# One transformer encoder step: attention, pooling, MLP, gated embedding, final normalisation

A Trainium2 kernel in raw Bass, and a series of changes to it. Each change is traced through the code, then its result is given.

Weights stream from DRAM through four `raw` slots on the sync queue; the scalar engine copies each half unit into `w_hi`, the vector engine forms the remainder `w_lo`, and the tensor engine adds three products per tile, mostly into the four one-bank tensors `acc`. The semaphores `lo_done`, `used` and `taken` order the loads, the products and the emptying of the banks, while `hc`, `fa`, `gv` and similar counts pass each chunk between the scalar and vector engines. The last two gate chunks, `LASTS` = 14 and 15, are handled in two token halves of 160, the second half's `w_hi` products in `acc[0]` and `acc[1]`. For each half the squares are summed by `token_sums`, the gpsimd engine takes the inverse root, `spread_root` spreads it over a bank, and `scaled` multiplies nine pieces of `h`. Each multiplication raises `yv`, for which the two store queues wait.

## The inputs

The reference program's inputs, by name, type and shape:

~~~text
x_prompt: float32 [1, 256, 2048]
x_sample: float32 [1, 64, 2048]
cache_k: float32 [1, 1, 128, 4, 64]
cache_v: float32 [1, 1, 128, 4, 64]
state_pool: float32 [1, 1, 15, 1024]
p_prompt: float32 [1, 1, 256, 256]
p_sample: float32 [1, 1, 64, 256]
g_mix: float32 [1, 2048]
w_in: float32 [1, 2048, 6656]
attn_sinks: float32 [1, 16]
w_branch_a: float32 [1, 1024, 2048]
pool_group_w: float32 [1, 4, 256, 256]
pool_scale: float32 [1, 1024]
w_branch_b: float32 [1, 1024, 2048]
w_out: float32 [1, 2048, 2048]
g_mlp: float32 [1, 2048]
w_up: float32 [1, 2048, 8192]
w_down: float32 [1, 8192, 2048]
g_ple: float32 [1, 2048]
w_ple_gate: float32 [1, 2048, 2048]
w_ple_proj: float32 [1, 256, 2048]
g_ple_post: float32 [1, 2048]
g_final: float32 [2048]
~~~

## The kernel

This version passes the check below. Parts that the changes do not touch are left out, as marked.

~~~python
from contextlib import ExitStack, contextmanager
import concourse.bass as bass
from concourse import mybir
ALU = mybir.AluOpType
ACT = mybir.ActivationFunctionType
AX = mybir.AxisListType
F32 = mybir.dt.float32
F32R = mybir.dt.float32r
P = 128
D = 2048
SEQ, DEC = 256, 64
T = DEC + SEQ
CHUNK = 64
HD = 64
NH, NKV = 16, 4
FF = 4 * D
PLE = 256
POOL_W = (16, 8, 4, 2)
HIST = max(POOL_W) - 1
EPS = 1e-6
MASK = -1e30
KD = D // P
KA = KD // 2
KP = PLE // P
NPAIR = NKV * HD // P
QPP = KA // NPAIR
FB = 4
KF = FF // P // FB
TILES = 16
UNIT = TILES * P
HALF = UNIT // 2
RAW = 4
SPLIT = 4
BANKS = 4
AHEAD = 2
SPLIT_AFTER = 4
U_FIRST = 0
U_KV = U_FIRST + 1
U_Q = U_KV + 2 * NPAIR
U_U = U_Q + KA
U_POOL = U_U + KA
U_MIX = U_POOL + 1
MIX = 6
U_OUT = U_MIX + KA * MIX
U_P0 = U_OUT + KD
U_MLP = U_P0 + 1
U_LAST = U_MLP + (FB - 1) * 2 * KF
U_GATE = U_LAST + 2 * KF
UNITS = U_GATE + KD
C_U = U_U - U_KV
C_POOL = C_U + KA
C_MIX = C_POOL + KA
C_OUT = C_MIX + KA * 8
C_P0 = C_OUT + KD
C_MLP = C_P0 + KD // 2
C_LAST = C_MLP + (FB - 1) * 2 * KF
C_GATE = C_LAST + 2 * KF
assert RAW == 4 and not any(c % BANKS for c in (C_U, C_POOL, C_MIX, C_OUT, C_P0, C_MLP, C_LAST, C_GATE))
STORED_FIRST = U_LAST - 1
def stored(u):
    return STORED_FIRST if u == U_FIRST else u - 1 if u < U_LAST else u
KX = 3 * CHUNK + SEQ
NB = T // CHUNK
KEYS = 2 * CHUNK
def window(b):
    return 0 if b == 0 else CHUNK * (b + 1)
PL = 2 * HIST + T
PL_S, PL_P = HIST, 2 * HIST + DEC
GROUPS = [(b, p) for p in range(NPAIR) for b in range(NB)]
NG = len(GROUPS)
STEPS = NG + 3
PAIR = QPP * CHUNK
assert PAIR == QPP // 2 * KEYS and NG % 2 == 0
U_STEP = U_Q + QPP
assert U_STEP + STEPS - 1 == U_POOL
DOUBLINGS = [POOL_W[c * P * len(POOL_W) // (KA * P)].bit_length() - 1 for c in range(KA)]
C_OWN = KA // 2
DOUBLED = [sum(DOUBLINGS[:c + 1]) for c in range(KA)]
@contextmanager
def fours(eng, first, end):
    with eng.Fori(0, (end - first) // 4, 1) as k:
        yield k * 4 + first
PARTS = ((0, T // 2), (T // 2, T))
LASTS = (KD - 2, KD - 1)
NLAST = len(LASTS)
TP = T // 2
NB_LAST = 2
X_PARTS = 8
HALVED = 3
WARM = 8
FIRST_PIECES = (0, HALF // 2, HALF)
SUM_AT = 12
Y_PIECES = ((0, 1), (1, 2), *((c, c + 2) for c in range(2, KD, 2)))
SUM_IN_LAST = 8
def small_ready(eng, used, full, u, n, o):
    if o % 4 == 3:
        eng.wait_ge(used, 2 * u + o // 4 + 1)
    else:
        eng.wait_ge(full, 6 * n + 3 * (o // 4) + o % 4 + 1)
def encoder_step(nc, x, cache_k, cache_v, hist, p_in, weights, gains, post_scale, sinks, alibi,
                 inv_count, ident_in, y, kv_prompt, kv_sample, pool_out):
    ctx = ExitStack()
    with ctx:
        def sb(name, cols, dt=F32, on=ctx):
            return on.enter_context(nc.sbuf_tensor(name, [P, cols], dt))
        def psum(name):
            return ctx.enter_context(nc.psum_tensor(name, [P, 512], F32))
        def sem(name):
            return ctx.enter_context(nc.semaphore(name))
# ... lines 110 to 160 left out
        G_MIX, G_MLP, G_PLE, G_POST, G_FIN = range(5)
        pscale = sb("pscale", KA)
        sink, sink_in = sb("sink", KA), sb("sink_in", 2 * KA)
        def gain(g, c):
            return g_all[:, bass.ds(g * KD + c, 1)]
        def tt(c):
            return bass.ds(c * T, T)
        def duo(t, parity):
            return t[:, parity * T:(parity + 1) * T]
        def x_square(c):
            return duo(tv if c & 2 else sq, c % 2)
        acc = [psum(f"acc{i}") for i in range(BANKS)]
        def both(c, part, inner):
            pair, token = [TP if part else T, 2], [1, TP]
            return bass.AP(acc[LASTS.index(c) if part else c % BANKS], 0,
                           [[512, P], token, pair] if inner else [[512, P], pair, token])
        def half(t, at, part):
            a, z = PARTS[part]
            return t[:, at * T + a:at * T + z]
        sm_ps = ctx.enter_context(nc.psum_tensor("sm_ps", [P, 2 * 512], F32))
# ... lines 181 to 184 left out
        spill = nc.dram_tensor("e_spill", (P, KA * T), F32, kind="Internal").ap()
# ... lines 186 to 244 left out
        uh, ul = sem("uh"), sem("ul")
        gs = sem("gs")
        gv = sem("gv")
        last_sq = sem("last_sq")
        spread = sem("spread")
        yv = sem("yv")
        half_set, last_root = sem("half_set"), sem("last_root")
        part_pre, part_gate = sem("part_pre"), sem("part_gate")
        part_mul, part_sum = sem("part_mul"), sem("part_sum")
        part_sq, part_add = sem("part_sq"), sem("part_add")
        part_out, part_low_in = sem("part_out"), sem("part_low_in")
        y_out_b = sem("y_out_b")
        CONSTS = 16 * (8 + 4 * NPAIR)
        block = ctx.enter_context(nc.Block())
        def y_part(t, part, c, end):
            a, z = PARTS[part]
            return t[:, :].rearrange("p (c t) -> p c t", c=KD)[:, c:end, a:z]
        @block.sync
        def _(sp):
            def load(u, stored_at, slot):
                nc.sync.dma_start(raw[:, slot * UNIT:(slot + 1) * UNIT],
                                  weights[bass.ds(stored_at * P, P), :]).then_inc(raw_in[slot], 16)
            def load_part(u, a, z, done):
                at = stored(u) * P
                nc.sync.dma_start(raw[:, u * UNIT + a:u * UNIT + z], weights[at:at + P, a:z]).then_inc(done, 16)
            def load_x(i):
                n = KD * T // X_PARTS
                nc.sync.dma_start(h[:, i * n:(i + 1) * n], x[:, i * n:(i + 1) * n]).then_inc(x_in[i], 16)
            for a, z, done in zip(FIRST_PIECES, (*FIRST_PIECES[1:], UNIT), (quarter_in, first_in[0], raw_in[0])):
                load_part(U_FIRST, a, z, done)
# ... lines 275 to 284 left out
            for dst, src in ((pscale, post_scale), (icnt, inv_count), (ident, ident_in), (hst, hist)):
                nc.sync.dma_start(dst[:, :], src).then_inc(const_in, 16)
            load(3, stored(3), 3)
            for n in range(4 * NPAIR):
# ... lines 289 to 291 left out
                nc.sync.dma_start(
                    bias[to, (at + side * half) * KEYS:(at + (side + 1) * half) * KEYS].rearrange(
                        "t (c k) -> t c k", c=half),
                    alibi[of, at * KEYS:(at + QPP) * KEYS].rearrange(
                        "t (c o k) -> t c o k", c=half, o=2)[:, :, odd, :]).then_inc(const_in, 16)
            for n in range(4):
                side, odd = divmod(n, 2)
                to, of = (slice(h * CHUNK, (h + 1) * CHUNK) for h in (odd, side))
                nc.sync.dma_start(sink_in[to, side * KA:(side + 1) * KA], sinks[of, :]).then_inc(const_in, 16)
            sp.wait_ge(used, 2)
            load(RAW, stored(RAW), 0)
            for u in range(RAW + 1, 2 * RAW):
                sp.wait_ge(lo_done, 2 * (u - RAW))
                load(u, stored(u), u % RAW)
            sp.wait_ge(ev_dve, KA // 2)
            sp.wait_ge(ev_act, KA // 2)
            nc.sync.dma_start(spill, e_first[:, :]).then_inc(spilled, 16)
            tail_at = U_LAST - (U_LAST - RAW) % RAW
            with fours(sp, 2 * RAW, tail_at) as u:
                for s in range(RAW):
                    sp.wait_ge(lo_done, 2 * u + (2 * s - 2 * RAW))
                    load(u + s, u + (s - 1), s)
            for u in range(tail_at, U_LAST):
                sp.wait_ge(lo_done, 2 * (u - RAW))
                load(u, stored(u), u % RAW)
            with fours(sp, U_LAST, UNITS) as u:
                for s in range(RAW):
                    sp.wait_ge(lo_done, 2 * u + (2 * s - 2 * RAW))
                    load(u + s, u + s, (U_LAST + s) % RAW)
            for i, (c, end) in enumerate(Y_PIECES):
                sp.wait_ge(yv, i + 1)
                nc.sync.dma_start(y_part(y, 0, c, end), y_part(h, 0, c, end)).then_inc(y_out, 16)
            sp.wait_ge(y_out, 16 * len(Y_PIECES))
        @block.gpsimd
        def _(pool):
            nc.gpsimd.memset(odd_sum, 0.0).then_inc(xodd, 1)
            for n in range(KD // 2):
                pool.wait_ge(xs, 2 * n + 2)
                pool.wait_ge(xodd, n + 1)
                nc.gpsimd.tensor_tensor(odd_sum, odd_sum, x_square(2 * n + 1), ALU.add).then_inc(xodd, 1)
            pool.wait_ge(xodd, KD // 2 + 1)
            def embedding_square(n, src, square):
                if n:
                    pool.wait_ge(e_add, n)
                nc.gpsimd.tensor_tensor(square[:, :], src, src, ALU.mult).then_inc(e_s, 1)
                pool.wait_ge(e_s, n + 1)
                nc.gpsimd.tensor_tensor(esum[:, :], esum[:, :], square[:, :], ALU.add).then_inc(e_add, 1)
            pool.wait_ge(ml, 2)
            pool.wait_ge(taken, U_Q - U_KV)
            for c in range(KA):
                if c % 2:
                    pool.wait_ge(ev_act, c // 2 + 1)
                else:
                    pool.wait_ge(ev_dve, c // 2 + 1)
                embedding_square(c, e_first[:, tt(c)], e_sq_first)
            pool.wait_ge(const_in, CONSTS)
            for n in range(4):
                if n:
                    pool.wait_ge(sink_done, n)
                side, odd = divmod(n, 2)
                rows = slice(odd * CHUNK, (odd + 1) * CHUNK)
# ... lines 353 to 356 left out
            def probabilities(g):
                pool.wait_ge(at_r, g + 1)
                pg = prob[:, (g % 3) * QPP * KEYS:(g % 3 + 1) * QPP * KEYS].rearrange("p (c k) -> p c k", c=QPP)
                of = rec[:, g * QPP:(g + 1) * QPP].unsqueeze(2).broadcast_to([P, QPP, KEYS])
                nc.gpsimd.tensor_tensor(pg, pg, of, ALU.mult).then_inc(at_p, 1)
            pool.wait_ge(sink_done, 4)
            for g in range(U_U - U_STEP - 1):
                probabilities(g)
            n = 0
            for c in range(KA):
# ... lines 367 to 370 left out
                src = pline[:, (c % 2) * PL:(c % 2 + 1) * PL]
                pool.wait_ge(line_a, c + 1)
                pool.wait_ge(taken, C_U + c + 1)
                for k in range(DOUBLINGS[c]):
                    s = 1 << k
                    if k == 0 and c >= 2:
                        pool.wait_ge(p_d, 2 * c - 2)
                    if k == 1 and c:
                        pool.wait_ge(p_d, 2 * c)
                    dst = pacc[:, (n % 2) * PL:(n % 2 + 1) * PL]
                    if n:
                        pool.wait_ge(dbl, n)
                    nc.gpsimd.tensor_tensor(dst[:, 2 * s - 1:PL], src[:, 2 * s - 1:PL], src[:, s - 1:PL - s],
                                            ALU.add).then_inc(dbl, 1)
                    n += 1
                    src = dst
                    if k == min(2, DOUBLINGS[c]) - 1 and U_U - U_STEP - 1 + c < NG:
                        probabilities(U_U - U_STEP - 1 + c)
            for c in range(KA):
                pool.wait_ge(taken, C_P0 + c + 1)
                embedding_square(KA + c, e[:, tt(c)], e_sq)
            nc.gpsimd.memset(minus_half[:, :], -0.5).then_inc(half_set, 1)
            pool.wait_ge(half_set, 1)
            for part in range(2):
                cols = slice(part * NB_LAST, (part + 1) * NB_LAST)
                pool.wait_ge(n_var, 5 + part)
                nc.gpsimd.tensor_tensor(last_r[:, cols], last_var[:, cols], minus_half[:, cols],
                                        ALU.pow).then_inc(last_root, 1)
        @block.tensor
        def _(pe):
            def unit(u, parity, chunk, bank, depth, x_hi, x_lo, moving=None, ready=None, inner=False, spare={}):
                for t in range(TILES):
                    o, k = divmod(t, depth)
                    half = t // 8
                    if t % 8 == 0:
                        pe.wait_ge(lo_done, 2 * u + (half - 1))
                    if k == 0 and o not in spare and not (isinstance(chunk, int) and chunk + o < BANKS):
                        pe.wait_ge(taken, chunk + (o - BANKS + 1))
                    if ready:
                        ready(o, k)
                    at = (2 * parity + half) * HALF + (t % 8) * P
                    out = spare.get(o, acc[(bank + o) % BANKS])[:, 0:T]
                    m = moving(o, k) if moving else k
                    nc.tensor.matmul(out, w_hi[:, at:at + P], x_hi[:, m * T:(m + 1) * T], start=k == 0, stop=False)
                    nc.tensor.matmul(out, w_hi[:, at:at + P], x_lo[:, m * T:(m + 1) * T], start=False, stop=False)
                    mm = nc.tensor.matmul(out, w_lo[:, at:at + P], x_hi[:, m * T:(m + 1) * T],
                                          start=False, stop=k == depth - 1)
                    if t % 8 == 7:
                        mm.then_inc(used, 1)
                    elif inner and k == depth - 1:
                        mm.then_inc(full, 1)
            def partition_sum(n, *sources):
                if n >= 2:
                    pe.wait_ge(n_var, n - 1)
                for i, src in enumerate(sources):
                    mm = nc.tensor.matmul(sums[n % 2][:, 0:T], ones[:, :], src,
                                          start=i == 0, stop=i == len(sources) - 1)
                mm.then_inc(n_mm, 1)
            def split_sum(n):
                pe.wait_ge(part_l, n)
                pe.wait_ge(n_var, n - 1)
                for i, part in enumerate((part_hi, part_lo)):
                    mm = nc.tensor.matmul(sums[n % 2][:, 0:T], ones_r[:, :], part[:, :], start=i == 0, stop=i == 1)
                mm.then_inc(n_mm, 1)
            def step(i):
                if 0 <= i - 2 < NG:
# ... lines 437 to 532 left out
            def embed(u, chunk):
                unit(u, u % 2, chunk, 0, KP, p_hi, p_lo, moving=lambda o, k: k,
                     ready=lambda o, k: pe.wait_ge(el, k + 1), inner=True, spare=embed_spare)
            embed(U_P0, C_P0)
            split_sum(1)
            def up_down(u0, c0, n, at, between=None):
                with fours(pe, 0, KF) as i:
                    for s in range(4):
                        unit(i + u0 + s, (at + s) % 2, i + c0 + s, s, KD, xa_hi, xa_lo,
                             ready=(lambda o, k: pe.wait_ge(fl, k + 1)) if s == 0 else None)
                if between:
                    between()
                with fours(pe, 0, KF) as i:
                    for s in range(4):
                        unit(i + u0 + (KF + s), (at + s) % 2, i + c0 + (KF + s), s, KF, xb_hi, xb_lo,
                             ready=(lambda o, k: pe.wait_ge(ul, n + (2 + k + 1))) if s == 0 else None)
            with pe.Fori(0, FB - 1, 1) as b:
                up_down(b * (2 * KF) + U_MLP, b * (2 * KF) + C_MLP, b * KF, U_MLP)
            def embedding_sum():
                split_sum(2)
            up_down(U_LAST, C_LAST, (FB - 1) * KF, U_LAST, embedding_sum)
            def gate(u, s, ready=None):
                unit(u + s, (U_GATE + s) % 2, u + (s + C_GATE - U_GATE), s, KD, xa_hi, xa_lo, ready=ready)
            for s in range(4):
                gate(U_GATE, s, (lambda o, k: pe.wait_ge(fl, KD + k + 1)) if s == 0 else None)
                if s == 0:
                    split_sum(3)
# ... lines 560 to 564 left out
            def low_products(c):
                u = U_GATE + c
                pe.wait_ge(taken, C_GATE + c - BANKS + 1)
                for k in range(KD):
                    side = k // 8
                    if k % 8 == 0:
                        pe.wait_ge(lo_done, 2 * u + (side - 1))
                    at = (2 * (u % 2) + side) * HALF + (k % 8) * P
                    nc.tensor.matmul(acc[c % BANKS][:, 0:T], w_lo[:, at:at + P], xa_hi[:, tt(k)], start=k == 0, stop=False)
            def high_products(c, part, between=None):
                a, z = PARTS[part]
                for k in range(KD):
                    at = (2 * (U_GATE + c) % 4 + k // 8) * HALF + (k % 8) * P
                    if between and k == SUM_IN_LAST:
                        between()
                    if part == 0 and k == 0:
                        bank = acc[c % BANKS]
                        nc.tensor.matmul(bank[:, a:z], w_hi[:, at:at + P], xa_both[:, 0, k, a:z], start=False, stop=False)
                        nc.tensor.matmul(bank[:, T:T + TP], w_hi[:, at:at + P], xa_both[:, 1, k, a:z],
                                         start=False, stop=False)
                        continue
                    mm = nc.tensor.matmul(both(c, part, False), w_hi[:, at:at + P], xa_both[:, :, k, a:z],
                                          start=part == 1 and k == 0, stop=k == KD - 1)
                mm.then_inc(used, 1)
            def fillers(n):
                for i in range(n):
                    nc.tensor.matmul(m_ps[:, :], w_hi[:, 0:P], xa_hi[:, 0:4 * P], start=True, stop=True)
            def token_sums(bank, src, at, first, last):
                for i, new in enumerate((0, TP - P)):
                    mm = nc.tensor.matmul(bank[:, i:i + 1], src[:, at + new:at + new + P], ones[:, 0:1],
                                          start=first and (i == 0 or last), stop=last and (i == 1 or first))
                return mm
            def spread_root(bank, part):
                pe.wait_ge(last_root, part + 1)
                for i, (new, end) in enumerate(((0, P), (P, TP))):
                    col = part * NB_LAST + i
                    mm = nc.tensor.matmul(bank[:, new:end], last_r[:, col:col + 1].broadcast_to([P, P]),
                                          ident[:, P - (end - new):P], start=True, stop=True)
                mm.then_inc(spread, 1)
            def first_sum():
                pe.wait_ge(part_add, NLAST)
                token_sums(m_ps, sumsq, 0, True, True).then_inc(n_mm, 1)
            for c in LASTS:
                low_products(c)
                high_products(c, 0)
            for i, c in enumerate(LASTS):
                pe.wait_ge(taken, C_GATE + LASTS[0] - BANKS + 3 + i)
                high_products(c, 1, first_sum if c == LASTS[-1] else None)
            spread_root(s_ps, 0)
            pe.wait_ge(part_add, 2 * NLAST - 1)
            token_sums(t_ps, sumsq, TP, True, False)
            fillers(3)
            pe.wait_ge(last_sq, 2)
            token_sums(t_ps, sq, LASTS[-1] % 2 * T + TP, False, True).then_inc(n_mm, 1)
            fillers(4)
            spread_root(o_ps, 1)
        @block.scalar
        def _(act):
            def split(u, at, halves=range(2)):
                slot = at % RAW
                for half in halves:
                    in_halves = isinstance(u, int) and u < HALVED
                    if in_halves and half == 0:
                        act.wait_ge(first_in[u], 16)
                    elif half == 0 or in_halves:
                        act.wait_ge(raw_in[slot], rounds(u, at))
                    if not (isinstance(u, int) and u <= AHEAD):
                        act.wait_ge(used, 2 * u + (half - SPLIT + 1))
                    dst = (2 * (at % 2) + half) * HALF
                    src = slot * UNIT + half * HALF
                    nc.scalar.activation(w_hi[:, dst:dst + HALF], raw[:, src:src + HALF],
                                         ACT.Copy).then_inc(hi_done, 1)
            def rounds(u, at):
                return 4 * u + (16 - 4 * (at % RAW))
            def ahead(u, at, halves=range(2)):
                split(u + AHEAD, at + AHEAD, halves)
            def part_high(n, of, done, count):
                act.wait_ge(done, count)
                if n > 1:
                    act.wait_ge(n_mm, n)
                nc.scalar.activation(part_hi[:, :], of[:, :], ACT.Copy).then_inc(part_h, 1)
            def root(n, var, out, cols=T):
                act.wait_ge(n_var, n + 1)
                nc.scalar.activation(out[:, 0:cols], var[:, 0:cols], ACT.Sqrt).then_inc(n_std, 1)
            for k in range(KP):
                nc.scalar.dma_start(p_first[:, tt(k)], p_in[:, tt(k)]).then_inc(p_in_first[k], 16)
            nc.scalar.dma_start(g_all[:, :], gains).then_inc(gains_in, 16)
            act.wait_ge(hc, 2)
            nc.scalar.activation(sg[:, 0:1], ones[:, 0:1], ACT.Sqrt)
            def evict_first(c):
                small_ready(act, used, full, U_FIRST, 0, c)
                nc.scalar.activation(e_first[:, tt(c)], first_bank[c][:, 0:T], ACT.Copy).then_inc(ev_act, 1)
            def high(c):
                if c % 2 == 0:
                    act.wait_ge(x_in[c // 2], 16)
                nc.scalar.activation(xa_hi[:, tt(c)], h[:, tt(c)], ACT.Copy, scale=gain(G_MIX, c)).then_inc(xh, 1)
# ... lines 661 to 716 left out
            def exponents(i):
                if i < NG:
                    act.wait_ge(at_m, i + 1)
                    for c in range(QPP):
                        at = ((i % 3) * QPP + c) * KEYS
                        n = i * QPP + c
                        nc.scalar.activation(prob[:, at:at + KEYS], prob[:, at:at + KEYS], ACT.Exp,
                                             bias=neg[:, n:n + 1], accum_out=rs[:, n:n + 1])
                    mine = slice(i * QPP, (i + 1) * QPP)
                    nc.scalar.activation(es[:, mine], es[:, mine], ACT.Exp).then_inc(at_e, 1)
            act.wait_ge(spilled, 16)
            def pool_high(c):
                act.wait_ge(p_d, 2 * c + 2)
                nc.scalar.activation(d_hi[:, tt(c)], duo(tv, c % 2), ACT.Copy).then_inc(ph, 1)
            def history(c):
                line = pline[:, (c % 2) * PL:(c % 2 + 1) * PL]
                if c >= 2:
                    act.wait_ge(p_d, 2 * (c - 1))
                nc.scalar.activation(line[:, 0:HIST], hst[:, c * HIST:(c + 1) * HIST], ACT.Copy).then_inc(line_a, 1)
# ... lines 736 to 790 left out
            def finish(n, c, g, high, parity):
                square(n, parity)
                nc.scalar.activation(high[:, tt(c)], duo(tv, parity), ACT.Copy, scale=gain(g, c)).then_inc(fh, 1)
                nc.scalar.activation(h[:, tt(c)], duo(tv, parity), ACT.Copy).then_inc(hc, 1)
            def square(n, parity):
                act.wait_ge(fa, n + 1)
                nc.scalar.activation(duo(sq, parity), duo(tv, parity), ACT.Square).then_inc(fs, 1)
            def out_chunks(first, end):
                with fours(act, first, end) as i:
                    for s in range(4):
                        ahead(i + (U_OUT + s), U_OUT + s)
                        act.wait_ge(taken, i + (C_OUT + s + 1))
                        finish(i + s, i + s, G_MLP, xa_hi, s % 2)
# ... lines 804 to 811 left out
            def up(u0, c0, n, at, first=0, end=KF):
                with fours(act, first, end) as i:
                    for s in range(4):
                        ahead(i + u0 + s, at + s)
                        act.wait_ge(taken, i + c0 + (s + 1))
                        act.wait_ge(ul, i + n + (s + 1))
                        nc.scalar.activation(duo(sq, s % 2), duo(tv, s % 2), ACT.Square)
                        nc.scalar.activation(xb_hi[:, bass.ds((i + s) * T, T)], duo(tv, s % 2),
                                             ACT.Square).then_inc(uh, 1)
            with act.Fori(0, FB - 1, 1) as b:
                up(b * (2 * KF) + U_MLP, b * (2 * KF) + C_MLP, b * KF, U_MLP)
# ... lines 823 to 828 left out
            act.wait_ge(ul, 2 + FB * KF)
            def last_down(first, end):
                with fours(act, first, end) as i:
                    for s in range(4):
                        ahead(i + (U_LAST + KF + s), U_LAST + KF + s)
                        act.wait_ge(taken, i + (C_LAST + KF + s + 1))
                        finish(i + (KD + s), i + s, G_PLE, xa_hi, s % 2)
# ... lines 836 to 841 left out
            def gate(n, parity):
                act.wait_ge(taken, n + (C_GATE + 1))
                nc.scalar.activation(duo(tv, parity), duo(tv, parity), ACT.Sigmoid).then_inc(gs, 1)
                act.wait_ge(gv, 3 * n + 3)
                square(n + 2 * KD, parity)
                nc.scalar.activation(h[:, tt(n)], duo(tv, parity), ACT.Copy, scale=gain(G_FIN, n)).then_inc(hc, 1)
            for c in range(4):
                if c:
                    ahead(U_GATE + c, U_GATE + c)
                gate(c, c % 2)
            with fours(act, 4, KD - 4) as i:
                for s in range(4):
                    ahead(i + (U_GATE + s), U_GATE + s)
                    gate(i + s, s % 2)
            for c in range(KD - 4, LASTS[0]):
                ahead(U_GATE + c, U_GATE + c)
                gate(c, c % 2)
            def part_gated(n, c, part):
                act.wait_ge(part_pre, n + 1)
                nc.scalar.activation(half(tv, c % 2, part), half(tv, c % 2, part), ACT.Sigmoid).then_inc(part_gate, 1)
                act.wait_ge(part_sum, n + 1)
                if c != LASTS[-1]:
                    nc.scalar.activation(half(sq, c % 2, part), half(tv, c % 2, part), ACT.Square).then_inc(part_sq, 1)
                nc.scalar.activation(half(h, c, part), half(tv, c % 2, part), ACT.Copy,
                                     scale=gain(G_FIN, c)).then_inc(part_out, 1)
            act.wait_ge(fa, 2 + 2 * KD + LASTS[0])
            n = 0
            for part in range(2):
                for c in LASTS:
                    part_gated(n, c, part)
                    n += 1
            for i, (c, end) in enumerate(Y_PIECES):
                act.wait_ge(yv, len(Y_PIECES) + i + 1)
                nc.scalar.dma_start(y_part(y, 1, c, end), y_part(h, 1, c, end)).then_inc(y_out_b, 16)
            act.wait_ge(y_out_b, 16 * len(Y_PIECES))
        @block.vector
        def _(dve):
            def split(u, at, halves=range(2)):
                for half in halves:
                    dve.wait_ge(hi_done, 2 * u + (half - 1))
                    dst = (2 * (at % 2) + half) * HALF
                    src = (at % RAW) * UNIT + half * HALF
                    nc.vector.tensor_tensor(w_lo[:, dst:dst + HALF], raw[:, src:src + HALF],
                                            w_hi[:, dst:dst + HALF], ALU.subtract).then_inc(lo_done, 1)
            def ahead(u, at, halves=range(2)):
                split(u + AHEAD, at + AHEAD, halves)
            def factor(n, var, out, cols=T):
                inverse_root(n, var, out, cols)
                newton(n, var, out, cols)
            def inverse_root(n, var, out, cols=T):
                dve.wait_ge(n_mm, n + 1)
                nc.vector.tensor_scalar(var[:, 0:cols], sums[n % 2][:, 0:cols], 1.0 / D, EPS,
                                        ALU.mult, ALU.add).then_inc(n_var, 1)
                dve.wait_ge(n_std, n + 1)
                nc.vector.reciprocal(out[:, 0:cols], out[:, 0:cols]).then_inc(n_r, 1)
            def newton(n, var, out, cols=T):
# ... lines 898 to 904 left out
                nc.vector.scalar_tensor_tensor(out=f, in0=v, scalar=1.5, in1=f,
                                               op0=ALU.add, op1=ALU.mult).then_inc(n_r, 1)
                dve.wait_ge(n_r, 4 * n + 4)
            def part_low(n, of):
                dve.wait_ge(part_h, n)
                nc.vector.tensor_tensor(part_lo[:, :], of[:, :], part_hi[:, :], ALU.subtract).then_inc(part_l, 1)
            def clear_sum(n):
                nc.vector.memset(sumsq[:, :], 0.0).then_inc(zero, 1)
                dve.wait_ge(zero, n + 1)
            nc.vector.memset(w_lo[:, 3 * HALF:3 * HALF + 512].bitcast(F32), 0.0).then_inc(warm, 1)
            nc.vector.memset(ones[:, :], 1.0).then_inc(hc, 2)
            dve.wait_ge(hc, 2)
            nc.vector.memset(sumsq[:, :], 0.0).then_inc(fill, 1)
            nc.vector.memset(esum[:, :], 0.0).then_inc(ml, 2)
# ... lines 919 to 924 left out
            def evict_first(c):
                small_ready(dve, used, full, U_FIRST, 0, c)
                nc.vector.tensor_copy(e_first[:, tt(c)], first_bank[c][:, 0:T]).then_inc(ev_dve, 1)
            def low(c):
                dve.wait_ge(xh, c + 1)
                nc.vector.scalar_tensor_tensor(out=xa_lo[:, tt(c)], in0=h[:, tt(c)], scalar=gain(G_MIX, c),
                                               in1=xa_hi[:, tt(c)], op0=ALU.mult, op1=ALU.subtract).then_inc(xl, 1)
# ... lines 932 to 973 left out
            def link(ins):
                small[0] += 1
                ins.then_inc(at_c, 1)
                dve.wait_ge(at_c, small[0])
            def denominators(g):
                if 0 <= g < NG:
                    mine = slice(g * QPP, (g + 1) * QPP)
                    dve.wait_ge(at_e, g + 1)
                    link(nc.vector.tensor_tensor(rs[:, mine], rs[:, mine], es[:, mine], ALU.add))
                    nc.vector.reciprocal(rec[:, mine], rs[:, mine]).then_inc(at_r, 1)
# ... lines 984 to 1059 left out
            def pool_low(c):
                dve.wait_ge(ph, c + 1)
                nc.vector.tensor_tensor(d_lo[:, tt(c)], duo(tv, c % 2), d_hi[:, tt(c)], ALU.subtract).then_inc(pl, 1)
# ... lines 1063 to 1131 left out
            def residual(c, bank, out):
                nc.vector.tensor_tensor(out, h[:, tt(c)], acc[bank][:, 0:T], ALU.add).then_inc(taken, 1)
            def finish(n, c, g, high, low, parity):
                dve.wait_ge(fh, n + 1)
                nc.vector.scalar_tensor_tensor(out=low[:, tt(c)], in0=duo(tv, parity), scalar=gain(g, c),
                                               in1=high[:, tt(c)], op0=ALU.mult, op1=ALU.subtract).then_inc(fl, 1)
                add_square(n, parity)
            def add_square(n, parity):
                dve.wait_ge(fs, n + 1)
                dve.wait_ge(fa, n + 2)
                nc.vector.tensor_tensor(sumsq[:, :], sumsq[:, :], duo(sq, parity), ALU.add).then_inc(fa, 1)
            nc.vector.memset(ones_r[:, :].bitcast(F32), 1.0)
            dve.wait_ge(h_in, 16)
            def out_chunks(first, end):
                with fours(dve, first, end) as i:
                    for s in range(4):
                        c = i + s
                        dve.wait_ge(used, 2 * i + (2 * (U_OUT + s) + 2))
                        dve.wait_ge(hc, c + 1)
                        residual(c, s, duo(tv, s % 2))
                        ahead(i + (U_OUT + s), U_OUT + s)
                        finish(c, c, G_MLP, xa_hi, xa_lo, s % 2)
# ... lines 1154 to 1158 left out
            def embed(u, n):
                for o in range(KD // 2):
                    if o == 2:
                        part_low(1, sumsq)
                    small_ready(dve, used, full, u, 2 + n, o)
                    of = embed_spare.get(o, acc[o % BANKS])
                    nc.vector.tensor_copy(e[:, tt(n * (KD // 2) + o)], of[:, 0:T]).then_inc(taken, 1)
                    if o >= KD // 2 - 2:
                        ahead(u, u, [o - (KD // 2 - 2)])
# ... lines 1168 to 1191 left out
            def last_down(first, end):
                with fours(dve, first, end) as i:
                    for s in range(4):
                        dve.wait_ge(used, 2 * i + (2 * (U_LAST + KF + s) + 2))
                        dve.wait_ge(hc, i + (KD + s + 1))
                        residual(i + s, s, duo(tv, s % 2))
                        ahead(i + (U_LAST + KF + s), U_LAST + KF + s)
                        finish(i + (KD + s), i + s, G_PLE, xa_hi, xa_lo, s % 2)
# ... lines 1200 to 1207 left out
            clear_sum(2)
            def ple_chunk(n, bank, between=None):
                parity = bank % 2
                dve.wait_ge(hc, n + (2 * KD + 1))
                dve.wait_ge(used, 2 * n + (2 * U_GATE + 2))
                nc.vector.tensor_tensor(duo(tv, parity), acc[bank][:, 0:T], r[:, :], ALU.mult).then_inc(taken, 1)
                if between:
                    between()
# ... lines 1216 to 1218 left out
                dve.wait_ge(gs, n + 1)
                nc.vector.tensor_tensor(ple[:, :], ple[:, :], duo(tv, parity), ALU.mult).then_inc(gv, 1)
                dve.wait_ge(gv, 3 * n + 2)
                nc.vector.tensor_tensor(duo(tv, parity), h[:, tt(n)], ple[:, :], ALU.add).then_inc(gv, 1)
                add_square(n + 2 * KD, parity)
            dve.wait_ge(e_back, 16)
            for c in range(4):
                ple_chunk(c, c, (lambda: ahead(U_GATE + c, U_GATE + c)) if c else None)
            with fours(dve, 4, KD - 4) as i:
                for s in range(4):
                    ple_chunk(i + s, s, lambda: ahead(i + (U_GATE + s), U_GATE + s))
            for c in range(KD - 4, LASTS[0]):
                ple_chunk(c, c % BANKS, lambda: ahead(U_GATE + c, U_GATE + c))
            for i, c in enumerate(LASTS):
                nc.vector.scalar_tensor_tensor(out=sg[:, tt(i)], in0=e[:, tt(c)], scalar=gain(G_POST, c), in1=re[:, :],
                                               op0=ALU.mult, op1=ALU.mult).then_inc(gv, 1)
            def order(c, part):
                return part * NLAST + LASTS.index(c)
            def part_evict(c, part):
                n = order(c, part)
                to = half(tv, c % 2, part)
                if part == 0:
                    dve.wait_ge(hc, 2 * KD + c + 1)
                    dve.wait_ge(fa, 2 + 2 * KD + LASTS[0])
                dve.wait_ge(used, 2 * (U_GATE + LASTS[0]) + n + 1)
                a, z = PARTS[part]
                nc.vector.tensor_reduce(to, both(c, part, True), AX.X, ALU.add).then_inc(taken, 1)
                dve.wait_ge(taken, C_GATE + LASTS[0] + n + 1)
                if part == 1:
                    nc.vector.tensor_tensor(to, acc[c % BANKS][:, a:z], to, ALU.add).then_inc(part_low_in, 1)
                    dve.wait_ge(part_low_in, LASTS.index(c) + 1)
                nc.vector.tensor_tensor(to, to, r[:, a:z], ALU.mult).then_inc(part_pre, 1)
            def part_product(c, part):
                n = order(c, part)
                dve.wait_ge(gv, 3 * LASTS[0] + LASTS.index(c) + 1)
                dve.wait_ge(part_gate, n + 1)
                own = half(sg, LASTS.index(c), part)
                nc.vector.tensor_tensor(own, own, half(tv, c % 2, part), ALU.mult).then_inc(part_mul, 1)
            def part_chunk(c, part):
                n = order(c, part)
                dve.wait_ge(part_mul, n + 1)
                nc.vector.tensor_tensor(half(tv, c % 2, part), half(h, c, part), half(sg, LASTS.index(c), part),
                                        ALU.add).then_inc(part_sum, 1)
            def part_square(part):
                n = order(LASTS[-1], part)
                of = half(tv, LASTS[-1] % 2, part)
                dve.wait_ge(part_sum, n + 1)
                nc.vector.tensor_tensor(half(sq, LASTS[-1] % 2, part), of, of, ALU.mult).then_inc(last_sq, 1)
            def part_total(c, part):
                if c == LASTS[-1]:
                    dve.wait_ge(last_sq, part + 1)
                    dve.wait_ge(part_add, part * NLAST + NLAST - 1)
                else:
                    dve.wait_ge(part_sq, part * (NLAST - 1) + LASTS.index(c) + 1)
                    dve.wait_ge(fa, 2 + 2 * KD + LASTS[0])
                own = half(sumsq, 0, part)
                nc.vector.tensor_tensor(own, own, half(sq, c % 2, part), ALU.add).then_inc(part_add, 1)
            def part_mean(part, bank):
                dve.wait_ge(n_mm, 5 + part)
                nc.vector.tensor_scalar(last_var[:, part * NB_LAST:(part + 1) * NB_LAST], bank[:, 0:NB_LAST],
                                        1.0 / D, EPS, ALU.mult, ALU.add).then_inc(n_var, 1)
            def scaled(part, bank, i):
                c, end = Y_PIECES[i]
                if end > LASTS[0]:
                    dve.wait_ge(part_out, (part + 1) * NLAST)
                if i == 0:
                    dve.wait_ge(hc, 2 * KD + LASTS[0] + 2)
                    dve.wait_ge(spread, part + 1)
                by = bank[:, 0:TP].unsqueeze(1).broadcast_to([P, end - c, TP])
                nc.vector.tensor_tensor(y_part(h, part, c, end), y_part(h, part, c, end), by, ALU.mult).then_inc(yv, 1)
            first, last = LASTS
            part_evict(first, 0)
            part_product(first, 0)
            part_chunk(first, 0)
            part_total(first, 0)
            part_evict(last, 0)
            part_product(last, 0)
            part_chunk(last, 0)
            part_square(0)
            part_total(last, 0)
            part_evict(first, 1)
            part_product(first, 1)
            part_mean(0, m_ps)
            part_chunk(first, 1)
            part_total(first, 1)
            part_evict(last, 1)
            part_product(last, 1)
            scaled(0, s_ps, 0)
            part_chunk(last, 1)
            scaled(0, s_ps, 1)
            part_square(1)
            scaled(0, s_ps, 2)
            part_mean(1, t_ps)
            for i in range(3, len(Y_PIECES)):
                scaled(0, s_ps, i)
            for i in range(len(Y_PIECES)):
                scaled(1, o_ps, i)
def _tiles(w, np):
    i, o = w.shape
    return w.reshape(i // P, P, o // P, P).transpose(2, 1, 0, 3)
def _units(w, np):
    t = _tiles(w, np)
    per = TILES // t.shape[2]
    n = t.shape[0] // per
    return t.reshape(n, per, P, t.shape[2], P).transpose(0, 2, 1, 3, 4).reshape(n, P, UNIT)
def kernel(**inputs):
# ... lines 1325 to 1353 left out
    def feature_major(s, p):
        t = np.concatenate([s, p]).T
        return np.ascontiguousarray(t.reshape(-1, P, T).transpose(1, 0, 2)).reshape(P, -1)
    def cols(v):
        return v.reshape(-1, P).T
# ... lines 1359 to 1366 left out
    def cached(c):
        return c[0, 0].reshape(KEYS, NKV * HD)[CHUNK:].T
# ... lines 1369 to 1383 left out
    for name, v in arrays.items():
        v = np.ascontiguousarray(v)
        sent[f"in_{name}"] = v
        args[name] = nc.dram_tensor(f"in_{name}", v.shape, mybir.dt.from_np(v.dtype), kind="ExternalInput").ap()
    for name, shape in outs.items():
        args[name] = nc.dram_tensor(f"out_{name}", shape, F32, kind="ExternalOutput").ap()
# ... lines 1390 to 1392 left out
    def rows(v):
        return v.T.reshape(1, 1, KEYS, NKV, HD)
# ... lines 1395 to 1401 left out
~~~

## The check

Each version is built for the chip and then run in the instruction-level simulator with its race detector on. The run must end, and the outputs must be finite and agree with the reference within bounds. A version can fail by a data race (a PSUM bank conflict among them), a semaphore race, a deadlock, NaN or inf, wrong values, a read of memory that it has not written, or a refusal by the build. The simulator fills memory that was never written with NaN and refuses most reads of bytes that still belong to an earlier tile.

## Change 1, to the kernel above

~~~diff
--- before.py
+++ after.py
@@ -91,7 +91,7 @@
 FIRST_PIECES = (0, HALF // 2, HALF)
 SUM_AT = 12
 Y_PIECES = ((0, 1), (1, 2), *((c, c + 2) for c in range(2, KD, 2)))
-SUM_IN_LAST = 8
+SUM_IN_LAST = 4
 def small_ready(eng, used, full, u, n, o):
     if o % 4 == 3:
         eng.wait_ge(used, 2 * u + o // 4 + 1)
@@ -608,7 +608,7 @@
                 low_products(c)
                 high_products(c, 0)
             for i, c in enumerate(LASTS):
-                pe.wait_ge(taken, C_GATE + LASTS[0] - BANKS + 3 + i)
+                pe.wait_ge(taken, C_GATE + LASTS[0] + i + 1)
                 high_products(c, 1, first_sum if c == LASTS[-1] else None)
             spread_root(s_ps, 0)
             pe.wait_ge(part_add, 2 * NLAST - 1)
~~~

The change moves `first_sum` inside the last high products from `k == 8` to `k == 4`, and raises the `taken` count awaited before each second-half `high_products` call. Two things are to be checked: whether each awaited `taken` count is reached by vector work needing no later matmul, and whether `part_add` reaches `NLAST` without needing the products queued behind `first_sum`.

`C_GATE` is 244 and `LASTS[0]` is 14, so the waits now ask for `taken` of 259 and 260. `ple_chunk` brings the count to 258 with chunk 13, and `part_evict(first, 0)` and `part_evict(last, 0)` add the next two. Those evictions wait for `used` of 459 and 460, which the two `high_products(c, 0)` calls raise ahead of the new waits. From other engines the vector engine needs between them only `hc` of 48, which `gate(13)` raises, and `part_gate` and `part_sq`, which the scalar engine gives after `part_pre` and `part_sum`. No second-half product is needed for either count.

`first_sum` waits for `part_add` of 2. `part_total(first, 0)` gives the first increment and `part_total(last, 0)` the second, after `part_square(0)` has raised `last_sq` to 1. Both stand in the vector block before `part_evict(first, 1)`, the first call to ask for `used` of 461. The twelve products from `k` = 4 onward feed only `used` 462, so nothing awaited lies behind the wait. Their sum stays open in `acc[1]`, a full bank of its own, while `token_sums` writes `m_ps`.

Verdict: it passes the check.

Result: the version passed the check.

## Change 2, to the kernel above

~~~diff
--- before.py
+++ after.py
@@ -91,7 +91,7 @@
 FIRST_PIECES = (0, HALF // 2, HALF)
 SUM_AT = 12
 Y_PIECES = ((0, 1), (1, 2), *((c, c + 2) for c in range(2, KD, 2)))
-SUM_IN_LAST = 8
+SUM_IN_LAST = 6
 def small_ready(eng, used, full, u, n, o):
     if o % 4 == 3:
         eng.wait_ge(used, 2 * u + o // 4 + 1)
@@ -318,10 +318,15 @@
                 for s in range(RAW):
                     sp.wait_ge(lo_done, 2 * u + (2 * s - 2 * RAW))
                     load(u + s, u + s, (U_LAST + s) % RAW)
-            for i, (c, end) in enumerate(Y_PIECES):
-                sp.wait_ge(yv, i + 1)
-                nc.sync.dma_start(y_part(y, 0, c, end), y_part(h, 0, c, end)).then_inc(y_out, 16)
-            sp.wait_ge(y_out, 16 * len(Y_PIECES))
+            def store(part, i, done):
+                c, end = Y_PIECES[i]
+                sp.wait_ge(yv, part * len(Y_PIECES) + i + 1)
+                nc.sync.dma_start(y_part(y, part, c, end), y_part(h, part, c, end)).then_inc(done, 16)
+            for i in range(len(Y_PIECES)):
+                store(0, i, y_out)
+            for i in range(1, len(Y_PIECES), 2):
+                store(1, i, y_out)
+            sp.wait_ge(y_out, 16 * (len(Y_PIECES) + len(Y_PIECES) // 2))
         @block.gpsimd
         def _(pool):
             nc.gpsimd.memset(odd_sum, 0.0).then_inc(xodd, 1)
@@ -588,7 +593,7 @@
                 mm.then_inc(used, 1)
             def fillers(n):
                 for i in range(n):
-                    nc.tensor.matmul(m_ps[:, :], w_hi[:, 0:P], xa_hi[:, 0:4 * P], start=True, stop=True)
+                    nc.tensor.matmul(acc[LASTS[0] % BANKS][:, :], w_hi[:, 0:P], xa_hi[:, 0:4 * P], start=True, stop=True)
             def token_sums(bank, src, at, first, last):
                 for i, new in enumerate((0, TP - P)):
                     mm = nc.tensor.matmul(bank[:, i:i + 1], src[:, at + new:at + new + P], ones[:, 0:1],
@@ -611,9 +616,11 @@
                 pe.wait_ge(taken, C_GATE + LASTS[0] - BANKS + 3 + i)
                 high_products(c, 1, first_sum if c == LASTS[-1] else None)
             spread_root(s_ps, 0)
+            pe.wait_ge(part_low_in, 1)
+            fillers(4)
             pe.wait_ge(part_add, 2 * NLAST - 1)
             token_sums(t_ps, sumsq, TP, True, False)
-            fillers(3)
+            fillers(7)
             pe.wait_ge(last_sq, 2)
             token_sums(t_ps, sq, LASTS[-1] % 2 * T + TP, False, True).then_inc(n_mm, 1)
             fillers(4)
@@ -860,20 +867,28 @@
                 act.wait_ge(part_pre, n + 1)
                 nc.scalar.activation(half(tv, c % 2, part), half(tv, c % 2, part), ACT.Sigmoid).then_inc(part_gate, 1)
                 act.wait_ge(part_sum, n + 1)
-                if c != LASTS[-1]:
+                if n == 2 * NLAST - 1:
+                    nc.scalar.activation(half(sq, c % 2, part), half(tv, c % 2, part), ACT.Square).then_inc(last_sq, 1)
+                elif c != LASTS[-1]:
                     nc.scalar.activation(half(sq, c % 2, part), half(tv, c % 2, part), ACT.Square).then_inc(part_sq, 1)
                 nc.scalar.activation(half(h, c, part), half(tv, c % 2, part), ACT.Copy,
                                      scale=gain(G_FIN, c)).then_inc(part_out, 1)
+            def mean_square(part, bank):
+                act.wait_ge(n_mm, 5 + part)
+                nc.scalar.activation(last_var[:, part * NB_LAST:(part + 1) * NB_LAST], bank[:, 0:NB_LAST], ACT.Copy,
+                                     bias=EPS, scale=1.0 / D).then_inc(n_var, 1)
             act.wait_ge(fa, 2 + 2 * KD + LASTS[0])
             n = 0
-            for part in range(2):
+            for part, bank in enumerate((m_ps, t_ps)):
                 for c in LASTS:
                     part_gated(n, c, part)
                     n += 1
-            for i, (c, end) in enumerate(Y_PIECES):
+                mean_square(part, bank)
+            for i in range(0, len(Y_PIECES), 2):
+                c, end = Y_PIECES[i]
                 act.wait_ge(yv, len(Y_PIECES) + i + 1)
                 nc.scalar.dma_start(y_part(y, 1, c, end), y_part(h, 1, c, end)).then_inc(y_out_b, 16)
-            act.wait_ge(y_out_b, 16 * len(Y_PIECES))
+            act.wait_ge(y_out_b, 16 * (len(Y_PIECES) // 2 + 1))
         @block.vector
         def _(dve):
             def split(u, at, halves=range(2)):
@@ -1234,7 +1249,7 @@
                                                op0=ALU.mult, op1=ALU.mult).then_inc(gv, 1)
             def order(c, part):
                 return part * NLAST + LASTS.index(c)
-            def part_evict(c, part):
+            def part_evict(c, part, between=None):
                 n = order(c, part)
                 to = half(tv, c % 2, part)
                 if part == 0:
@@ -1243,9 +1258,13 @@
                 dve.wait_ge(used, 2 * (U_GATE + LASTS[0]) + n + 1)
                 a, z = PARTS[part]
                 nc.vector.tensor_reduce(to, both(c, part, True), AX.X, ALU.add).then_inc(taken, 1)
+                if between:
+                    between(0)
                 dve.wait_ge(taken, C_GATE + LASTS[0] + n + 1)
                 if part == 1:
                     nc.vector.tensor_tensor(to, acc[c % BANKS][:, a:z], to, ALU.add).then_inc(part_low_in, 1)
+                    if between:
+                        between(1)
                     dve.wait_ge(part_low_in, LASTS.index(c) + 1)
                 nc.vector.tensor_tensor(to, to, r[:, a:z], ALU.mult).then_inc(part_pre, 1)
             def part_product(c, part):
@@ -1273,10 +1292,6 @@
                     dve.wait_ge(fa, 2 + 2 * KD + LASTS[0])
                 own = half(sumsq, 0, part)
                 nc.vector.tensor_tensor(own, own, half(sq, c % 2, part), ALU.add).then_inc(part_add, 1)
-            def part_mean(part, bank):
-                dve.wait_ge(n_mm, 5 + part)
-                nc.vector.tensor_scalar(last_var[:, part * NB_LAST:(part + 1) * NB_LAST], bank[:, 0:NB_LAST],
-                                        1.0 / D, EPS, ALU.mult, ALU.add).then_inc(n_var, 1)
             def scaled(part, bank, i):
                 c, end = Y_PIECES[i]
                 if end > LASTS[0]:
@@ -1298,17 +1313,12 @@
             part_total(last, 0)
             part_evict(first, 1)
             part_product(first, 1)
-            part_mean(0, m_ps)
             part_chunk(first, 1)
+            part_evict(last, 1, lambda i: scaled(0, s_ps, i))
             part_total(first, 1)
-            part_evict(last, 1)
             part_product(last, 1)
-            scaled(0, s_ps, 0)
+            scaled(0, s_ps, 2)
             part_chunk(last, 1)
-            scaled(0, s_ps, 1)
-            part_square(1)
-            scaled(0, s_ps, 2)
-            part_mean(1, t_ps)
             for i in range(3, len(Y_PIECES)):
                 scaled(0, s_ps, i)
             for i in range(len(Y_PIECES)):
~~~

The change moves the final mean and last square to the scalar engine, splits the second-half stores over two queues, reorders vector work and points `fillers` at `acc[LASTS[0] % BANKS]`. Two things are to be checked: whether `fillers` write that bank only after its last read, and whether the new waits among `mean_square`, `part_evict` and `spread_root` form no cycle.

`LASTS[0] % BANKS` is 2, so the fillers write `acc[2]`. Its readers in the final phase are `part_evict(first, 0)`, through `both(c, 0, True)`, and `part_evict(first, 1)`, which adds `acc[c % BANKS][:, a:z]` and raises `part_low_in` to 1. The calls for chunk 15 read `acc[3]` and `acc[1]`. The first `fillers(4)` stands behind `pe.wait_ge(part_low_in, 1)`, so the last read of `acc[2]` has completed before any filler writes it.

`part_total(last, 0)` brings `part_add` to 2, which releases `first_sum` and `n_mm` 5. `mean_square(0)` then raises `n_var` to 5, gpsimd raises `last_root` to 1, and `spread_root` raises `spread` to 1. Only after `part_chunk(first, 1)` does the vector engine wait for that, in `between(0)`. It goes on to `part_pre` 4 and `part_add` 3, and `part_chunk(last, 1)` gives `part_sum` 4. The scalar square raises `last_sq` to 2, from which follow `n_mm` 6, `n_var` 6, `last_root` 2 and `spread` 2. Each step uses only earlier ones, so no circle closes.

Verdict: it passes the check.

Result: the version passed the check.

## Change 3, on top of change 2

~~~diff
--- before.py
+++ after.py
@@ -92,6 +92,8 @@
 SUM_AT = 12
 Y_PIECES = ((0, 1), (1, 2), *((c, c + 2) for c in range(2, KD, 2)))
 SUM_IN_LAST = 6
+POOL_PIECES = (6, 7, 8)
+STORE_ORDER = (0, 1, 2, 6, 3, 4, 7, 5, 8)
 def small_ready(eng, used, full, u, n, o):
     if o % 4 == 3:
         eng.wait_ge(used, 2 * u + o // 4 + 1)
@@ -254,6 +256,7 @@
         part_sq, part_add = sem("part_sq"), sem("part_add")
         part_out, part_low_in = sem("part_out"), sem("part_low_in")
         y_out_b = sem("y_out_b")
+        r_copied, y_pool = sem("r_copied"), sem("y_pool")
         CONSTS = 16 * (8 + 4 * NPAIR)
         block = ctx.enter_context(nc.Block())
         def y_part(t, part, c, end):
@@ -320,9 +323,14 @@
                     load(u + s, u + s, (U_LAST + s) % RAW)
             def store(part, i, done):
                 c, end = Y_PIECES[i]
-                sp.wait_ge(yv, part * len(Y_PIECES) + i + 1)
+                if part:
+                    sp.wait_ge(yv, POOL_PIECES[0] + i + 1)
+                elif i in POOL_PIECES:
+                    sp.wait_ge(y_pool, i - POOL_PIECES[0] + 1)
+                else:
+                    sp.wait_ge(yv, i + 1)
                 nc.sync.dma_start(y_part(y, part, c, end), y_part(h, part, c, end)).then_inc(done, 16)
-            for i in range(len(Y_PIECES)):
+            for i in STORE_ORDER:
                 store(0, i, y_out)
             for i in range(1, len(Y_PIECES), 2):
                 store(1, i, y_out)
@@ -396,11 +404,19 @@
                 embedding_square(KA + c, e[:, tt(c)], e_sq)
             nc.gpsimd.memset(minus_half[:, :], -0.5).then_inc(half_set, 1)
             pool.wait_ge(half_set, 1)
-            for part in range(2):
+            def root_of(part):
                 cols = slice(part * NB_LAST, (part + 1) * NB_LAST)
                 pool.wait_ge(n_var, 5 + part)
                 nc.gpsimd.tensor_tensor(last_r[:, cols], last_var[:, cols], minus_half[:, cols],
                                         ALU.pow).then_inc(last_root, 1)
+            root_of(0)
+            pool.wait_ge(r_copied, 1)
+            pool.wait_ge(part_out, NLAST)
+            for i in POOL_PIECES:
+                c, end = Y_PIECES[i]
+                by = r[:, 0:TP].unsqueeze(1).broadcast_to([P, end - c, TP])
+                nc.gpsimd.tensor_tensor(y_part(h, 0, c, end), y_part(h, 0, c, end), by, ALU.mult).then_inc(y_pool, 1)
+            root_of(1)
         @block.tensor
         def _(pe):
             def unit(u, parity, chunk, bank, depth, x_hi, x_lo, moving=None, ready=None, inner=False, spare={}):
@@ -886,7 +902,7 @@
                 mean_square(part, bank)
             for i in range(0, len(Y_PIECES), 2):
                 c, end = Y_PIECES[i]
-                act.wait_ge(yv, len(Y_PIECES) + i + 1)
+                act.wait_ge(yv, POOL_PIECES[0] + i + 1)
                 nc.scalar.dma_start(y_part(y, 1, c, end), y_part(h, 1, c, end)).then_inc(y_out_b, 16)
             act.wait_ge(y_out_b, 16 * (len(Y_PIECES) // 2 + 1))
         @block.vector
@@ -1299,7 +1315,10 @@
                 if i == 0:
                     dve.wait_ge(hc, 2 * KD + LASTS[0] + 2)
                     dve.wait_ge(spread, part + 1)
-                by = bank[:, 0:TP].unsqueeze(1).broadcast_to([P, end - c, TP])
+                    if part == 0:
+                        nc.vector.tensor_copy(r[:, 0:TP], bank[:, 0:TP]).then_inc(r_copied, 1)
+                        dve.wait_ge(r_copied, 1)
+                by = (bank if part else r)[:, 0:TP].unsqueeze(1).broadcast_to([P, end - c, TP])
                 nc.vector.tensor_tensor(y_part(h, part, c, end), y_part(h, part, c, end), by, ALU.mult).then_inc(yv, 1)
             first, last = LASTS
             part_evict(first, 0)
@@ -1319,7 +1338,7 @@
             part_product(last, 1)
             scaled(0, s_ps, 2)
             part_chunk(last, 1)
-            for i in range(3, len(Y_PIECES)):
+            for i in range(3, POOL_PIECES[0]):
                 scaled(0, s_ps, i)
             for i in range(len(Y_PIECES)):
                 scaled(1, o_ps, i)
~~~

The change copies the first half's spread root into `r`, has the gpsimd engine scale `POOL_PIECES`, and renumbers the store waits. Two things are to be checked: whether no later instruction needs the old contents of `r[:, 0:TP]`, and whether every store's `yv` or `y_pool` count implies that its own piece of `h` has been scaled.

`r` holds the gate's scale, and `part_evict` multiplies by `r[:, a:z]`: columns 0 to 159 for part 0, 160 to 319 for part 1. The copy into `r[:, 0:TP]` runs inside `scaled(0, s_ps, 0)`, called from `part_evict(last, 1)`. By then `part_product(last, 0)` has waited for `part_gate` 2, which the scalar engine raised only after `part_pre` 2, so both part 0 multiplications are complete. The one multiplication still to come uses columns 160 to 319. Gpsimd reads the new columns after `r_copied` 1, and the vector engine waits for it too.

The vector engine now scales pieces 0 to 5 of the first half, `yv` 1 to 6, then nine of the second, 7 to 15. Second-half stores wait for 6 + `i` + 1, exactly their own piece, up to 15. Pieces 6, 7 and 8 raise `y_pool` to 1, 2 and 3, matching `i - POOL_PIECES[0] + 1`. Gpsimd scales them after `part_out` 2 and after `r_copied`, which follows the wait for `hc` 48, so `h` is final there. `STORE_ORDER` names each of the nine pieces once.

Verdict: it passes the check.

Result: the version passed the check.

## Change 4, on top of change 2

~~~diff
--- before.py
+++ after.py
@@ -1263,8 +1263,6 @@
                 dve.wait_ge(taken, C_GATE + LASTS[0] + n + 1)
                 if part == 1:
                     nc.vector.tensor_tensor(to, acc[c % BANKS][:, a:z], to, ALU.add).then_inc(part_low_in, 1)
-                    if between:
-                        between(1)
                     dve.wait_ge(part_low_in, LASTS.index(c) + 1)
                 nc.vector.tensor_tensor(to, to, r[:, a:z], ALU.mult).then_inc(part_pre, 1)
             def part_product(c, part):
~~~

The change removes the `between(1)` call that followed the `part_low_in` addition in `part_evict`. Two things are to be checked: whether each first-half piece in `Y_PIECES` is still scaled before the store that waits for its `yv` count, and whether `yv` still reaches the highest count awaited by the sync and scalar engines.

`part_evict(last, 1, lambda i: scaled(0, s_ps, i))` is the only call with `between`, and `between(1)` was the only call that scaled piece 1 of the first half. What remains is piece 0 from `between(0)`, piece 2, and pieces 3 to 8 from the loop. `store(0, 1, y_out)` waits for `yv` of 2, which the scaling of piece 2 now supplies. Chunk 1 of the first half would be stored without its factor, a wrong value.

The first half gives 1 + 1 + 6 = 8 increments of `yv`, and the second half, `scaled(1, o_ps, i)` for nine pieces, brings the total to 17. The sync queue's highest wait is `i` = 7 of the second half, 9 + 7 + 1 = 17, which is reached. The scalar queue's loop runs over `i` = 0, 2, 4, 6, 8, and at 8 it waits for 9 + 8 + 1 = 18.

By then the vector engine has finished its block, so nothing is left to raise `yv`. The scalar engine stays at its last store and the run cannot end. The unscaled piece is never compared, because the outputs are judged only after the end.

Verdict: it deadlocks.

Result: the version deadlocked.

~~~text
DeadlockException: Deadlock detected!
simulate(): machine quiescent with 5 timeline(s) still parked — deadlock:
  The program has branches, so an instruction said to be still to come may never run.
  Core 0: ACT is stuck at I-6415 (DMACopy, kernel.py:890): yv (Sem190) is 17 and must be >= 18. Everything found on this core that adds to it has run; DVE I-8648 (TensorTensor, kernel.py:1301) is the last in program order.
  Core 0: PL is stuck at I-8663 (EventSemaphore, just after kernel.py:402): barrier_Pool_Activation_PE_DVE_SP_gather (Sem96) is 3 and must be >= 4. ACT I-8654 (Drain, just after kernel.py:890) would add 1, but comes 2 instructions after I-6415, where ACT is stuck.
[cut]
~~~
